# A change to a kernel

A Trainium2 kernel in raw Bass. Each change is traced through the code before it is run; then its result is given, and at the end why.

## The inputs

From the reference program:

~~~python
D_MODEL = 1024
BATCH = 1
SEQ = 256
DEPTH = 2
N_META = 16
EPS = 1e-6
HY_WIDTH = D_MODEL
HY_ORDER = 2
HY_SHORT = 3
HY_BANDS = 16
HY_EMB = 2 * HY_BANDS + 1
HY_FILTER_HIDDEN = 64
HY_DECAY_PCT_SHORT = 0.3
HY_DECAY_PCT_LONG = 1.5
HY_DECAY_TARGET = 1e-2
HY_FILTER_OUT_SCALE = 0.02
LRU_WIDTH = D_MODEL
LRU_BLOCKS = 8
LRU_BLOCK = LRU_WIDTH // LRU_BLOCKS
LRU_CONV = 4
LRU_C = 8.0
LRU_A_MIN = 0.9
LRU_A_MAX = 0.999
RET_HEADS = 4
RET_DK = D_MODEL // RET_HEADS
RET_DV = D_MODEL // RET_HEADS
RET_WIDTH = RET_HEADS * RET_DV
RET_CHUNK = 128
ROPE_BASE = 10000.0
N_BRANCH = 3
BRANCH_WIDTH = D_MODEL
D_FF = ((8 * D_MODEL + 3 * 256 - 1) // (3 * 256)) * 256
OFF_LRU_X = HY_ORDER * HY_WIDTH + HY_WIDTH
OFF_LRU_G = OFF_LRU_X + LRU_WIDTH
OFF_Q = OFF_LRU_G + LRU_WIDTH
OFF_K = OFF_Q + RET_HEADS * RET_DK
OFF_V = OFF_K + RET_HEADS * RET_DK
OFF_G = OFF_V + RET_WIDTH
OFF_MERGE = OFF_G + RET_WIDTH
D_IN = OFF_MERGE + N_BRANCH * D_MODEL
~~~

The reference program's inputs, by name, type and shape:

~~~text
x: float32 [1, 256, 1024]
meta_tokens: float32 [16, 1024]
norm1_g: float32 [2, 1024]
w_in: float32 [2, 1024, 12288]
hy_conv_w: float32 [2, 3, 3072]
hy_conv_b: float32 [2, 3072]
hy_f_w1: float32 [2, 33, 64]
hy_f_b1: float32 [2, 64]
hy_f_w2: float32 [2, 64, 64]
hy_f_b2: float32 [2, 64]
hy_f_w3: float32 [2, 64, 64]
hy_f_b3: float32 [2, 64]
hy_f_freq: float32 [2, 64]
hy_f_wout: float32 [2, 64, 4096]
hy_skip: float32 [2, 2, 1024]
lru_conv_w: float32 [2, 4, 1024]
lru_conv_b: float32 [2, 1024]
lru_gate_w: float32 [2, 2, 2, 8, 128, 128]
lru_gate_b: float32 [2, 2, 2, 1024]
lru_lambda: float32 [2, 2, 1024]
w_branch: float32 [2, 3, 1024, 1024]
w_out: float32 [2, 1024, 1024]
norm2_g: float32 [2, 1024]
ffn_w_gu: float32 [2, 1024, 5632]
ffn_w_down: float32 [2, 2816, 1024]
final_g: float32 [1024]
~~~

## The kernel

This version passes the check below. Parts that the changes do not touch are left out, as marked.

~~~python
from contextlib import ExitStack
import numpy as np
import concourse.bass as bass
from concourse import mybir
P = 128
DEPTH = 2
D_MODEL = 1024
SEQ = 256
N_META = 16
T = SEQ + N_META
EPS = 1e-6
KC = D_MODEL // P
HEADS = 4
D_FF = 2816
FT = D_FF // P
HID = 64
EMB = 33
BANDS = 16
CHUNKS = [(0, 96), (96, 96), (192, 80)]
CM = 96
REM = T - 2 * P
TAIL = 32
ROWS = (P, P, 3 * TAIL)
N_PAT = 3
FW = 2 * 2 * P + N_PAT * P
NF = 512
HALF = 4
RAW = 5
SPL = 4
BANKS = 7
SG = 6
F32 = mybir.dt.float32
F32R = mybir.dt.float32r
ALU = mybir.AluOpType
ACT = mybir.ActivationFunctionType
C_N1, C_N2 = 0, 8
C_HW, C_HB = 16, 88
C_SKIP = 112
C_LW, C_LB = 128, 160
C_GB = 168
C_LAM = 200
N_PAR = 216
C_W1, C_W2, C_W3 = 0, 64, 128
C_B1, C_B2, C_B3, C_FR, C_SGN = 256, 257, 258, 259, 260
N_FIL = 261
def schedule():
    hy = lambda *js: [("hy", j) for j in js]
    lx = lambda *js: [("lx", j) for j in js]
    lg = lambda *js: [("lg", j) for j in js]
    s = [("u", 0)] + hy(16, 17, 18, 19) + [("H",)] + hy(20, 21, 22) + [("Fs", 0, 0)] + hy(23, 0) + [("FK", 0, 0), ("T", 0, 0)] + hy(1, 2) + [("W", 0, 0)] + hy(3) + [("c8",)] + hy(4)
    s += [("I", 0, 0), ("Fs", 0, 1)] + hy(5, 6) + [("FK", 0, 1), ("T", 0, 1)] + hy(7, 8) + [("W", 0, 1)] + hy(9, 10)
    s += [("I", 0, 1), ("Fs", 1, 0)] + hy(11, 12) + [("FK", 1, 0), ("T", 1, 0)] + hy(13, 14) + [("W", 1, 0)]
    s += hy(15) + lx(0, 1) + [("I", 1, 0), ("Fs", 1, 1)] + lx(2, 3) + [("FK", 1, 1), ("T", 1, 1)] + lx(4, 5)
    s += [("W", 1, 1)] + lx(6, 7) + lg(0) + [("I", 1, 1)] + lg(1, 2, 3, 4) + [("LX", 0)] + lg(5, 6) + [("G", 0)] + lg(7)
    m = [(k, 0, j) for j in range(8) for k in ("mg", "mp")] + [("mg", 1, j) for j in range(6)]
    lru = lambda f: [("La", f), 1, ("Lb", f), 2, ("Lc", f), 2, ("Ld", f), 1, ("Le", f), 1, ("Lf", f), 1, ("Lg", f)]
    chain = lru(0) + [("LX", 1), 2, ("G", 1), 1] + lru(1) + [3]
    for c in chain:
        if isinstance(c, tuple):
            s += [c]
# ... lines 61 to 64 left out
        s += [("mp", 1, j)]
        if j + 6 < 8:
            s += [("mg", 1, j + 6)]
    s += [("rq", 0), ("rv", 0), ("qlo", 0), ("rk", 0), ("rg", 0), ("klo", 0)]
    for h in range(HEADS):
        last = h == HEADS - 1
        s += [("RT", h), ("RS", h)]
        s += [("mg", 2, 0), ("mg", 2, 1)] if last else [("rv", h + 1)]
        s += [("RP", h)]
        s += [("mg", 2, 2)] if last else [("rq", h + 1)]
        s += [("RM", h)]
        s += [("mg", 2, 3)] if last else [("qlo", h + 1), ("rk", h + 1)]
        s += [("RV", h)]
        s += [("mg", 2, 4), ("mg", 2, 5)] if last else [("klo", h + 1), ("rg", h + 1)]
    s += [("mp", 2, 0), ("mp", 2, 1), ("mg", 2, 6), ("mg", 2, 7), ("mp", 2, 2), ("ms", 0), ("mp", 2, 3), ("mp", 2, 4),
          ("ms", 1), ("mp", 2, 5), ("mp", 2, 6), ("ms", 2), ("mp", 2, 7), ("ms", 3)]
    for k, n in (("wo", 0), ("dn", 1)):
# ... lines 82 to 115 left out
SPECTRA = [(0, 0), (0, 1), (1, 0), (1, 1), (2, 0)]
def item_jobs(it):
# ... lines 118 to 129 left out
        return [(it, 2)]
    if k in ("RT", "RS"):
        return [((k, it[1], c), 1) for c in range(3)]
    if k in ("u", "La", "Lb", "Lc", "Ld", "Le", "Lf", "Lg", "LX", "qlo", "klo", "ms", "nq", "nf", "c8",
             "H"):
        return []
    return [(it, 1)]
# ... lines 137 to 139 left out
        self.slabs, self.first_slab = [], {}
        self.bank, self.nth = {}, {}
        self.jobs = []
        self.before = {}
# ... lines 144 to 146 left out
        for it in self.items:
# ... lines 148 to 175 left out
    def place(self, it):
        return self.order[it[0]].index(it) + 1
    def jplace(self, job):
        return self.order[("job", job[0])].index(job) + 1
PLAN = Plan()
N_SLAB = len(PLAN.slabs)
NEXT = -(-N_SLAB // (RAW * SPL)) * RAW * SPL
SPLITS = [*range(SPL, N_SLAB), *range(NEXT, NEXT + SPL)]
TOGETHER = {("hy", 16): [("hy", 17), ("hy", 18)],
            ("fg", 0): [("fu", 0), ("fg", 1)]}
U = KC * T * 4
class Signals:
    def __init__(self, sem):
# ... lines 189 to 221 left out
        self.lru_tanh = sem("lru_tanh")
        self.lru_ab = sem("lru_ab")
        self.lru_ix = sem("lru_ix")
        self.lru_th = sem("lru_th")
        self.lru_sq = sem("lru_sq")
        self.lru_b = sem("lru_b")
        self.lru_scan = sem("lru_scan")
        self.lru_sum = sem("lru_sum")
        self.lru_y = sem("lru_y")
        self.l_hi = sem("l_hi")
        self.l_lo = sem("l_lo")
# ... lines 233 to 260 left out
        self.c8_done = sem("c8_done")
# ... lines 262 to 264 left out
def build(nc, h0, slabs, params, filt, wout, fin_g, cfwd, cinv, cfwd_s, cinv_s, rope, decay, window, zfeat, ident_in, out):
    plan = PLAN
    sems = []
    with ExitStack() as ctx:
        def sem(name):
            s = ctx.enter_context(nc.semaphore(name))
            sems.append(s)
            return s
        top = [(nc.sbuf_base + 31) // 32 * 32]
        def at(name, shape, offset, dt=F32):
            size = 4 * int(np.prod(shape[1:]))
            assert offset + size <= nc.sbuf_usable_end, (name, offset, size)
            return nc.alloc_sbuf_tensor_at(name, shape, dt, offset=offset)
        def sb(name, shape, dt=F32):
            t = at(name, shape, top[0], dt)
            top[0] += (4 * int(np.prod(shape[1:])) + 31) // 32 * 32
            return t
# ... lines 282 to 285 left out
        raw = at("raw", [P, RAW, KC * P], top[0] - 4 * RAW * KC * P)
        wh = sb("wh", [P, SPL, KC * P], F32R)
        warm = sb("warm", [P, 1])
        fwd_h = sb("fwd_h", [P, 2, FW], F32R)
        fwd_l = sb("fwd_l", [P, 2, FW], F32R)
        fwd_s = sb("fwd_s", [3 * TAIL, FW], F32R)
        inv_h = sb("inv_h", [P, 2, 2, T], F32R)
        inv_l = sb("inv_l", [P, 2, 2, T], F32R)
        inv_s = sb("inv_s", [P, T], F32R)
        inv_sl = sb("inv_sl", [P // 2, T], F32R)
        cs = sb("cs", [P, 2, T])
        ones = sb("ones", [P, P])
        ident = sb("ident", [P, P])
        zf = sb("zf", [EMB, T])
        par = sb("par", [P, N_PAR])
        fil = sb("fil", [P, N_FIL])
        c8 = sb("c8", [P, 2, 2 * KC])
# ... lines 303 to 305 left out
        ms = sb("ms", [P, T])
# ... lines 307 to 338 left out
        gl = at("gl", [P, KC, T], oL)
        lh = at("lh", [P, KC, T], oE, F32R)
        ll = at("ll", [P, KC, T], oE + U, F32R)
        lth = at("lth", [P, 2, HALF, T], oC)
        lr = at("lr", [P, 2, HALF, T], oD)
        li = at("li", [P, 2, HALF, T], oG)
        la2 = at("la2", [P, 2, HALF, T], U0)
# ... lines 346 to 351 left out
        rv = at("rv", [P, 2, T], o + 8704)
# ... lines 353 to 364 left out
        raw_fwd, raw_inv = at("raw_fwd", [P, 2, FW], oA), at("raw_inv", [P, 2, 2, T], oA + 8 * FW)
        raw_fs, raw_is = at("raw_fs", [3 * TAIL, FW], oA + 32768), at("raw_is", [P, T], oA + 32768 + 4 * FW)
        ps = ctx.enter_context(nc.psum_tensor("ps", [P, BANKS + 1, 512], F32))
# ... lines 368 to 372 left out
        S = Signals(sem)
        def made(job):
            b, n = plan.nth[job]
            return full[b], n
# ... lines 377 to 391 left out
        def rope_place(it):
            return [i for i in plan.items if i[0] in ("rq", "rk")].index(it) + 1
        def slab_used(n):
            if n < plan.first_down:
                job = plan.slab_job[n]
                return (S.pair_slab, job) if isinstance(job, int) else made(job)
            m = n - plan.first_down + 1
            if (8 * m) % FT == 0:
                return made(("dn", 8 * m // FT - 1))
            return down_slab, m - m // 11
        def split_count(n):
            return SPLITS.index(n) + 1
        def last_in_slot(n, slots):
            m = n - slots
            while m >= N_SLAB:
                m -= slots
            return m if m >= 0 else None
        def hy_dst(j):
            return (x1, x2, z)[j // KC][:, j % KC]
        def bank(job, m=P, n=T):
            return ps[0:m, plan.bank[job], 0:n]
        def pair(job):
            b = plan.bank[job]
            return ps[:, b:b + 2, 0:T]
        def load_params(eng, layer):
            return eng.dma_start(par[:], params[bass.ds(layer, 1)].rearrange("a p n -> p (a n)"))
        def load_fil(eng, layer):
            return eng.dma_start(fil[:], filt[bass.ds(layer, 1)].rearrange("a p n -> p (a n)"))
        def load_window(eng, f):
            return eng.dma_start(win[:], window[:, :, f * NF:(f + 1) * NF])
        def load_wout(eng, k):
            return eng.dma_start(wo_t[:], wout[bass.ds(k, 1)].rearrange("a p n -> p (a n)"))
        TWO_PI = 2 * np.pi
        PI_A = 6.28125
        PI_B = float(np.float32(TWO_PI - PI_A))
        PI_C = float(TWO_PI - PI_A - PI_B)
        PI_LE = 3.1415925
        MAGIC = 1.5 * 2.0 ** 23
        def mlp_argument(i, src, link):
            m = HID if i < 2 else P
            a, b, t = marg[0:m, 0], marg[0:m, 1], marg[0:m, 2]
            col = (C_B1, C_B2, C_B3)[i]
            link(nc.vector.tensor_scalar(t, src, fil[0:m, col:col + 1], fil[0:m, C_FR:C_FR + 1], ALU.add, ALU.mult))
            link(nc.vector.tensor_scalar(b, t, 1 / TWO_PI, MAGIC, ALU.mult, ALU.add))
            link(nc.vector.tensor_scalar(b, b, MAGIC, None, ALU.subtract))
            for p_ in (PI_A, PI_B, PI_C):
                link(nc.vector.scalar_tensor_tensor(out=t, in0=b, scalar=-p_, in1=t, op0=ALU.mult, op1=ALU.add))
            return nc.vector.tensor_scalar(a, t, PI_LE, -PI_LE, ALU.min, ALU.max)
        def mlp_sine(i):
            dst = (mact[0:HID, 0], mact[0:HID, 1], hdn_s[:])[i]
            return nc.scalar.activation(dst, marg[0:HID, 0] if i < 2 else marg[:, 0], ACT.Sin)
        def mlp_product(i, dst):
            w = (fil[0:EMB, C_W1:C_W1 + HID], fil[0:HID, C_W2:C_W2 + HID], fil[0:HID, C_W3:C_W3 + P])[i]
            return nc.tensor.matmul(dst[0:HID if i < 2 else P, 0:T], w, mact[0:HID, i - 1] if i else zf[:],
                                    start=True, stop=True)
        def features(link):
            link(nc.vector.memset(hdn_s[HID:P, 0:1], 0.0))
            return nc.vector.tensor_scalar(hdn_d[:], hdn_s[:], fil[:, C_SGN:C_SGN + 1], None, ALU.mult)
        c_h, c_net, c_slab, c_mat, c_rest = sem("c_h"), sem("c_net"), sem("c_slab"), sem("c_mat"), sem("c_rest")
        c_ones, c_sq, c_ms, c_rec, c_rstd = sem("c_ones"), sem("c_sq"), sem("c_ms"), sem("c_rec"), sem("c_rstd")
        c_mlp, c_arg, c_sin, c_feat, c_step = sem("c_mlp"), sem("c_arg"), sem("c_sin"), sem("c_feat"), sem("c_step")
        c_wh, c_wl, c_hi, c_lo = sem("c_wh"), sem("c_wl"), sem("c_hi"), sem("c_lo")
        with nc.Block() as block:
            @block.sync
            def _(sp):
                sp.dma_start(h[:, 0:4], h0[:, 0:4]).then_inc(c_h, 16)
                sp.dma_start(h[:, 4:8], h0[:, 4:8]).then_inc(c_h, 16)
                sp.dma_start(zf[:], zfeat).then_inc(c_net, 16)
                load_fil(sp, 0).then_inc(c_net, 16)
                for n in range(SPL):
                    sp.dma_start(raw[:, n], slabs[n]).then_inc(c_slab, 16)
                sp.dma_start(raw_fwd[:], cfwd).then_inc(c_mat, 16)
                sp.dma_start(raw_inv[:], cinv).then_inc(c_mat, 16)
                sp.dma_start(raw_fs[:], cfwd_s).then_inc(c_mat, 16)
                sp.dma_start(raw_is[:], cinv_s).then_inc(c_mat, 16)
                load_params(sp, 0).then_inc(c_rest, 16)
                load_window(sp, 0).then_inc(c_rest, 16)
                load_wout(sp, 0).then_inc(c_rest, 16)
                sp.dma_start(cs[:], rope).then_inc(c_rest, 16)
                sp.dma_start(ident[:], ident_in).then_inc(c_rest, 16)
                sp.dma_start(finp[:], fin_g).then_inc(c_rest, 16)
                sp.wait_ge(c_rest, 16 * 6)
            @block.scalar
            def _(act):
                act.wait_ge(c_h, 32)
                for j in range(KC):
                    nc.scalar.activation(utmp[:, j], h[:, j], ACT.Square).then_inc(c_sq, 1)
                for i in range(3):
                    act.wait_ge(c_arg, i + 1)
                    mlp_sine(i).then_inc(c_sin, 1)
                act.wait_ge(c_rec, 1)
                nc.scalar.activation(rstd[:], ms[:], ACT.Sqrt).then_inc(c_rstd, 1)
                act.wait_ge(c_slab, 16 * SPL)
                for n in range(SPL):
                    nc.scalar.activation(wh[:, n], raw[:, n], ACT.Copy).then_inc(c_wh, 1)
                act.wait_ge(c_mat, 16 * 4)
                nc.scalar.activation(fwd_h[:], raw_fwd[:], ACT.Copy).then_inc(c_hi, 1)
                nc.scalar.activation(inv_h[:], raw_inv[:], ACT.Copy).then_inc(c_hi, 1)
                nc.scalar.activation(fwd_s[:], raw_fs[:], ACT.Copy).then_inc(c_hi, 1)
                nc.scalar.activation(inv_s[:], raw_is[:], ACT.Copy).then_inc(c_hi, 1)
                act.wait_ge(c_rstd, 1)
                act.wait_ge(c_hi, 4)
            @block.tensor
            def _(pe):
                pe.wait_ge(c_ones, 1)
                for j in range(KC):
                    pe.wait_ge(c_sq, j + 1)
                    ins = nc.tensor.matmul(ps[:, BANKS, 0:T], ones[:], utmp[:, j], start=(j == 0), stop=(j == KC - 1))
                ins.then_inc(c_ms, 1)
                for i in range(3):
                    if i == 0:
                        pe.wait_ge(c_net, 32)
                    else:
                        pe.wait_ge(c_sin, i)
                    mlp_product(i, ps[:, i]).then_inc(c_mlp, 1)
            @block.vector
            def _(dve):
                steps = [0]
                def link(ins):
                    steps[0] += 1
                    ins.then_inc(c_step, 1)
                    dve.wait_ge(c_step, steps[0])
                nc.vector.memset(ones[:], 1.0).then_inc(c_ones, 1)
                dve.wait_ge(c_ms, 1)
                link(nc.vector.tensor_scalar(ms[:], ps[:, BANKS, 0:T], 1.0 / D_MODEL, EPS, ALU.mult, ALU.add))
                for i in range(3):
                    dve.wait_ge(c_mlp, i + 1)
                    mlp_argument(i, ps[0:HID if i < 2 else P, i, 0:T], link).then_inc(c_arg, 1)
                    if i == 0:
                        nc.vector.reciprocal(ms[:], ms[:]).then_inc(c_rec, 1)
                dve.wait_ge(c_sin, 3)
                features(link).then_inc(c_feat, 1)
                for n in range(SPL):
                    dve.wait_ge(c_wh, n + 1)
                    nc.vector.tensor_tensor(wl[:, n], raw[:, n], wh[:, n].bitcast(F32), ALU.subtract).then_inc(c_wl, 1)
                dve.wait_ge(c_hi, 1)
                nc.vector.tensor_tensor(fwd_l[:], raw_fwd[:], fwd_h[:].bitcast(F32), ALU.subtract).then_inc(c_lo, 1)
                dve.wait_ge(c_hi, 2)
                nc.vector.tensor_tensor(inv_l[:], raw_inv[:], inv_h[:].bitcast(F32), ALU.subtract).then_inc(c_lo, 1)
                dve.wait_ge(c_hi, 3)
                mid = slice(TAIL, 2 * TAIL)
                nc.vector.tensor_tensor(fwd_s[mid], raw_fs[mid], fwd_s[mid].bitcast(F32), ALU.subtract).then_inc(c_lo, 1)
                dve.wait_ge(c_hi, 4)
                nc.vector.tensor_tensor(inv_sl[:], raw_is[0:P // 2], inv_s[0:P // 2].bitcast(F32),
                                        ALU.subtract).then_inc(c_lo, 1)
                dve.wait_ge(c_feat, 1)
                dve.wait_ge(c_wl, SPL)
                dve.wait_ge(c_lo, 4)
        def layer_body(layer, block):
            @block.sync
            def _(sp):
                for n in SPLITS:
                    if last_in_slot(n, RAW) is not None:
                        sp.wait_ge(*slab_used(last_in_slot(n, RAW)))
                    row = layer * N_SLAB + (n if n < N_SLAB else N_SLAB + n - NEXT)
                    sp.dma_start(raw[:, n % RAW], slabs[bass.ds(row, 1)].rearrange("a p n -> p (a n)")) \
                        .then_inc(raw_in[n % RAW], 16)
                    if n == plan.first_slab[("fg", 8)]:
                        sp.wait_ge(S.u_f32, 2 * KC)
                        load_params(sp, layer + 1).then_inc(S.par_next, 16)
                        load_fil(sp, layer + 1).then_inc(S.par_next, 16)
                sp.wait_ge(S.par_next, 32)
            @block.gpsimd
            def _(pool):
                n = 0
                for it in plan.items:
                    if it[0] == "W":
                        for c in range(2):
                            t = (tmp_a, tmp_b)[c]
                            pool.wait_ge(S.z_prod, 3 * n + c + 1)
                            nc.gpsimd.tensor_tensor(t[:, 0], t[:, 0], t[:, 1], ALU.subtract).then_inc(S.pq, 1)
                            nc.gpsimd.tensor_tensor(t[:, 2], t[:, 2], t[:, 3], ALU.add).then_inc(S.pq, 1)
                        n += 1
                    if it[0] == "La":
                        f = it[1]
                        pool.wait_ge(S.gate_done, 16 * (f + 1))
                        for d in range(2):
                            nc.gpsimd.tensor_tensor(li[:, d], li[:, d], xc[:, 4 * f:4 * f + 4], ALU.mult).then_inc(S.lru_ix, 1)
                    if it[0] in ("rq", "rk"):
                        a, b = rot["qk".index(it[0][1])]
                        pool.wait_ge(S.rope_ab, rope_place(it))
                        nc.gpsimd.tensor_tensor(a[:, 0], a[:, 0], b[:, 1], ALU.subtract).then_inc(S.rope_f, 1)
                        nc.gpsimd.tensor_tensor(a[:, 1], a[:, 1], b[:, 0], ALU.add).then_inc(S.rope_f, 1)
            @block.scalar
            def _(act):
                steps = [0]
                splits = [0]
                def link(ins):
                    steps[0] += 1
                    ins.then_inc(act_step, 1)
                    act.wait_ge(act_step, steps[0])
                def split_to(n):
                    while splits[0] < len(SPLITS) and SPLITS[splits[0]] < n:
                        m = SPLITS[splits[0]]
                        act.wait_ge(raw_in[m % RAW], 16 * sum(q % RAW == m % RAW for q in SPLITS[:splits[0] + 1]))
                        act.wait_ge(*slab_used(last_in_slot(m, SPL)))
                        nc.scalar.activation(wh[:, m % SPL], raw[:, m % RAW], ACT.Copy).then_inc(slab_hi, 1)
                        splits[0] += 1
                def rnd(dst, src):
                    return nc.scalar.activation(dst, src, ACT.Copy)
                def load_filter(k):
                    act.wait_ge(S.sd_win, 6 * k)
                    act.wait_ge(*made(("Fs", (k - 1) // 2, (k - 1) % 2, 2, 1)))
                    load_window(act, k % 2).then_inc(win_in, 16)
                    load_wout(act, layer * 4 + k).then_inc(win_in, 16)
                c = {}
                def nth(name):
                    c[name] = c.get(name, 0) + 1
                    return c[name]
                for it in plan.items:
                    k = it[0]
                    split_to(plan.first_slab[it] + SPL)
                    if k == "M":
                        act.wait_ge(S.mlp_arg, it[1] + 1)
                        mlp_sine(it[1]).then_inc(S.mlp_sin, 1)
                    if k == "Fs":
                        for n in range(6):
# ... lines 609 to 656 left out
                    if k == "nf":
                        nc.scalar.activation(warm[:], ones[:, 0:1], ACT.Sqrt)
                        act.wait_ge(S.ms_rec, it[1] + 1)
                        nc.scalar.activation(rstd[:], ms[:], ACT.Sqrt).then_inc(S.rstd_done, 1)
                    if k == "u":
                        for j in range(KC):
# ... lines 663 to 676 left out
                    if k == "lg":
                        act.wait_ge(*made(it))
                        if it[1] == 0:
                            act.wait_ge(S.sd_win, 24)
                            act.wait_ge(*made(("Fs", 1, 1, 2, 1)))
                        nc.scalar.activation(gl[:, it[1]], bank(it), ACT.Gelu_apprx_tanh).then_inc(S.lg_done, 1)
                    if k == "LX":
                        f = it[1]
# ... lines 685 to 688 left out
                    if k == "G":
                        f = it[1]
                        if f == 1:
                            act.wait_ge(S.lru_scan, 2)
                        else:
                            act.wait_ge(S.b_lo, KC)
# ... lines 695 to 704 left out
                    if k in ("La", "Lb"):
                        f = it[1]
                        if k == "La":
                            act.wait_ge(S.gate_done, 16 * (f + 1))
                            act.wait_ge(S.c8_done, 2)
                        else:
                            act.wait_ge(S.lru_tanh, 8 * (f + 1))
                        for d in range(2):
                            for n in range(HALF):
                                col = d * KC + HALF * f + n
                                if k == "La":
                                    nc.scalar.activation(lth[:, d, n], lr[:, d, n], ACT.Tanh,
                                                             scale=c8[:, 0, col:col + 1]).then_inc(S.lru_tanh, 1)
                                else:
                                    nc.scalar.activation(lr[:, d, n], lr[:, d, n], ACT.Exp,
                                                             scale=c8[:, 1, col:col + 1]).then_inc(S.lru_ab, 1)
                    if k == "Ld":
                        act.wait_ge(S.lru_th, it[1] + 1)
                        nc.scalar.activation(lth[:], lth[:], ACT.Sqrt).then_inc(S.lru_sq, 1)
                    if k == "Lg":
                        f = it[1]
                        act.wait_ge(S.lru_y, f + 1)
                        rnd(lh[:, 4 * f:4 * f + 4], lth[:, 0]).then_inc(S.l_hi, 1)
                    if k == "mg":
                        s = (plan.place(it) - 1) % SG
# ... lines 730 to 735 left out
                    if k == "rv":
                        split_to(plan.first_slab[it] + 1 + SPL)
                        act.wait_ge(*made(it))
                        if it[1] == 0:
                            act.wait_ge(S.l_lo, 2)
                        nc.scalar.copy(rv[:], pair(it)).then_inc(S.rv_done, 1)
                    if k in ("rq", "rk"):
                        split_to(plan.first_slab[it] + 1 + SPL)
# ... lines 744 to 766 left out
                            act.wait_ge(S.b_lo, KC + it[1])
                        nc.scalar.copy(ry[:], pair(it)).then_inc(S.y_done, 1)
                    if k == "RM":
                        act.wait_ge(S.mean_done, it[1] + 1)
                        nc.scalar.activation(rsq[:], ry[:], ACT.Square).then_inc(S.rsq_done, 1)
                    if k == "RV":
                        act.wait_ge(S.var_rec, it[1] + 1)
                        nc.scalar.activation(rstd[:], ms[:], ACT.Sqrt).then_inc(S.rstd_r, 1)
                        act.wait_ge(S.yb_done, it[1] + 1)
                        rnd(bh[:, 2 * it[1]:2 * it[1] + 2], ry[:]).then_inc(S.b_hi, 1)
# ... lines 777 to 796 left out
            def _(dve):
                steps = [0]
                splits = [0]
                def link(ins):
                    steps[0] += 1
                    ins.then_inc(dve_step, 1)
                    dve.wait_ge(dve_step, steps[0])
                def split_to(n):
                    while splits[0] < len(SPLITS) and SPLITS[splits[0]] < n:
                        m = SPLITS[splits[0]]
                        dve.wait_ge(slab_hi, splits[0] + 1)
                        nc.vector.tensor_tensor(wl[:, m % RAW], raw[:, m % RAW], wh[:, m % SPL].bitcast(F32),
                                                ALU.subtract).then_inc(slab_lo, 1)
                        splits[0] += 1
                def rest(dst, src, hi):
                    return nc.vector.tensor_tensor(dst, src, hi.bitcast(F32), ALU.subtract)
                c = {}
                def nth(name):
                    c[name] = c.get(name, 0) + 1
                    return c[name]
                last3 = slice(2 * TAIL, 3 * TAIL)
                for it in plan.items:
# ... lines 819 to 846 left out
                        def lo(n):
                            cc, x = n // 2, n % 2
                            dve.wait_ge(S.sd_hi, nth("sd_hi"))
                            if cc < 2:
                                rest(sp_l[:, cc, x], tmp_a[:, n % 4], sp_h[:, cc, x]).then_inc(S.sd_lo, 1)
                            else:
                                rest(sd_s[last3, x], tmp_a[last3, n % 4], sd_s[last3, x]).then_inc(S.sd_lo, 1)
# ... lines 854 to 888 left out
                        def lo(cc):
                            for x in range(2):
                                dve.wait_ge(S.pq_hi, nth("pq_hi"))
                                rest(sp_l[:, cc, x], (tmp_a, tmp_b)[cc][:, 2 * x], sp_h[:, cc, x]).then_inc(S.pq_lo, 1)
# ... lines 893 to 928 left out
                    if k == "nf":
                        n = it[1]
                        dve.wait_ge(S.ms_sum, n + 1)
                        link(nc.vector.tensor_scalar(ms[:], ps[:, BANKS, 0:T], 1.0 / D_MODEL, EPS, ALU.mult, ALU.add))
                        nc.vector.reciprocal(ms[:], ms[:]).then_inc(S.ms_rec, 1)
                        if n:
                            split_to(NEXT + SPL)
# ... lines 936 to 948 left out
                    if k == "hy":
# ... lines 950 to 956 left out
                        nc.vector.scalar_tensor_tensor(out=y[:, 0:T - 1], in0=x[:, 1:T], scalar=par[:, col:col + 1],
                                                           in1=y[:, 0:T - 1], op0=ALU.mult, op1=ALU.add).then_inc(S.hy_done, 1)
                    if k == "lx":
                        j = it[1]
# ... lines 961 to 974 left out
                        rest(ll[:, 4 * f:4 * f + 4], xc[:, 4 * f:4 * f + 4], lh[:, 4 * f:4 * f + 4]).then_inc(S.lx_lo, 1)
                    if k == "G":
                        split_to(plan.first_slab[it] + 2 + SPL)
                    if k == "Lc":
                        flat = lambda t: t.rearrange("p a b t -> p (a b t)")
                        dve.wait_ge(S.lru_ab, 8 * (it[1] + 1))
                        link(nc.vector.tensor_tensor(la2[:], lr[:], lr[:], ALU.mult))
                        nc.vector.scalar_tensor_tensor(out=flat(lth[:]), in0=flat(la2[:]), scalar=1.0,
                                                           in1=flat(lth[:]), op0=ALU.add, op1=ALU.mult).then_inc(S.lru_th, 1)
                    if k == "Le":
                        dve.wait_ge(S.lru_sq, it[1] + 1)
                        dve.wait_ge(S.lru_ix, 2 * (it[1] + 1))
                        nc.vector.tensor_tensor(li[:], li[:], lth[:], ALU.mult).then_inc(S.lru_b, 1)
                    if k in ("Le", "Lf"):
                        f, d = it[1], "ef".index(k[1])
                        way = (lambda t: t, lambda t: t[:, ::-1])[d]
                        dve.wait_ge(S.lru_b, f + 1)
                        for n in range(HALF):
                            ins = nc.vector.tensor_tensor_scan(way(la2[:, d, n]), way(lr[:, d, n]), way(li[:, d, n]), 0.0,
                                                               ALU.mult, ALU.add)
                        ins.then_inc(S.lru_scan, 1)
                    if k == "Lg":
                        f = it[1]
                        dve.wait_ge(S.lru_scan, 2 * (f + 1))
                        link(nc.vector.tensor_tensor(lth[:, 0], la2[:, 0], la2[:, 1], ALU.add))
                        nc.vector.tensor_tensor(lth[:, 0], lth[:, 0], gl[:, 4 * f:4 * f + 4], ALU.mult).then_inc(S.lru_y, 1)
                        dve.wait_ge(S.l_hi, f + 1)
                        rest(ll[:, 4 * f:4 * f + 4], lth[:, 0], lh[:, 4 * f:4 * f + 4]).then_inc(S.l_lo, 1)
                    if k == "mp":
                        b, j = it[1:]
# ... lines 1005 to 1010 left out
                        else:
                            dve.wait_ge(S.mp_done, 8 * b)
                            link(nc.vector.tensor_tensor(s, s, bank(it), ALU.mult))
                            nc.vector.tensor_tensor(merged[:, j], merged[:, j], s, ALU.add).then_inc(S.mp_done, 1)
                    if k in ("rq", "rk"):
                        r = rope_place(it)
# ... lines 1017 to 1035 left out
                        def lo(cc):
                            cn = CHUNKS[cc][1]
                            n = nth("sc_lo")
                            dve.wait_ge(S.sc_hi, n)
                            rest(sc_l[0:cn, cc], sc[0:cn, n % 2], sc_h[0:cn, cc]).then_inc(S.sc_lo, 1)
# ... lines 1041 to 1092 left out
                def free(job):
                    for j in plan.before[job]:
                        reader, n = freed(j)
                        pe.wait_ge(reader, n)
                def passes(dst, tiles):
                    n = len(tiles)
                    for i, (sh, sl, mh, ml) in enumerate(tiles):
                        nc.tensor.matmul(dst, sh, mh, start=(i == 0), stop=False)
                        nc.tensor.matmul(dst, sl, mh, start=False, stop=False)
                        ins = nc.tensor.matmul(dst, sh, ml, start=False, stop=(i == n - 1))
                    return ins
                def weight(slab, t):
                    return wh[:, slab % SPL, t * P:(t + 1) * P], wl[:, slab % RAW, t * P:(t + 1) * P]
                def wait_split(n):
                    if n >= SPL:
                        pe.wait_ge(slab_lo, split_count(n))
                def project(dst, xh, xl, ready=None):
                    n = slab_at[0]
                    slab_at[0] += 1
                    wait_split(n)
                    for t in range(KC):
                        if ready:
                            pe.wait_ge(ready[0], ready[1][t])
                        (sh, sl), first = weight(n, t), t == 0
                        nc.tensor.matmul(dst, sh, xh[:, t], start=first, stop=False)
                        nc.tensor.matmul(dst, sl, xh[:, t], start=False, stop=False)
                        ins = nc.tensor.matmul(dst, sh, xl[:, t], start=False, stop=(t == KC - 1))
                    return ins
                def transform(dst, columns, terms):
                    n = len(terms)
                    for i, (vh, vl, vs, at_) in enumerate(terms):
                        cols = slice(columns + at_, columns + at_ + P)
                        for p in range(2):
                            nc.tensor.matmul(dst, fwd_h[:, p, cols], vh(p), start=(i == p == 0), stop=False)
                            nc.tensor.matmul(dst, fwd_l[:, p, cols], vh(p), start=False, stop=False)
                            nc.tensor.matmul(dst, fwd_h[:, p, cols], vl(p), start=False, stop=False)
                        ins = nc.tensor.matmul(dst, fwd_s[:, cols], vs, start=False, stop=(i == n - 1))
                    return ins
# ... lines 1131 to 1317 left out
            def _(dve):
                for j in range(KC):
                    nc.vector.scalar_tensor_tensor(out=utmp[:, j, N_META:T], in0=h[:, j, N_META:T],
                                                   scalar=finp[:, j:j + 1], in1=rstd[:, N_META:T],
                                                   op0=ALU.mult, op1=ALU.mult).then_inc(e_y, 1)
            @block.sync
            def _(sp):
                for q in range(4):
                    sp.wait_ge(e_y, 2 * q + 2)
                    sp.dma_start(out[:, 2 * q:2 * q + 2], utmp[:, 2 * q:2 * q + 2, N_META:T]).then_inc(e_out, 16)
                sp.wait_ge(e_out, 64)
# ... lines 1329 to 1332 left out
    def chunked(a):
        r = np.zeros((CM, 3, *a.shape[1:]), np.float32)
        for c, (c0, cn) in enumerate(CHUNKS):
            r[:cn, c] = a[c0:c0 + cn]
        return r
    def rows(a):
        return np.ascontiguousarray(a[:2 * P].reshape(2, P, -1).transpose(1, 0, 2)).astype(np.float32)
# ... lines 1340 to 1346 left out
    cinv = rows(np.concatenate([ic, is_], 1)).reshape(P, 2, 2, T)
    cinv_s = np.concatenate(2 * [ic[2 * P:], -ic[2 * P:], is_[2 * P:], is_[2 * P:]]).astype(np.float32)
# ... lines 1349 to 1353 left out
    lg = np.log1p(-(2.0 ** (-5.0 - np.arange(HEADS))))
    decay = chunked((np.exp(dist[:, None, :] * lg[None, :, None]) / 16.0))
    tn = (np.arange(T, dtype=np.float32) / np.float32(T - 1)).astype(np.float64)
    lo, hi = np.log(1e-2) / 1.5, np.log(1e-2) / 0.3
# ... lines 1358 to 1364 left out
    zfeat = np.concatenate([tn[:, None], np.cos(w), np.sin(w)], 1).T.astype(np.float32)
# ... lines 1366 to 1371 left out
    slabs = np.empty((DEPTH * N_SLAB + SPL, P, KC, P), f32)
    for l in range(DEPTH):
        tiles = lambda w: w.reshape(w.shape[0] // P, P, w.shape[1] // P, P)
        src = {
            "in": tiles(i["w_in"][l]).transpose(2, 1, 0, 3),
            "branch": np.concatenate([tiles(i["w_branch"][l, b]).transpose(2, 1, 0, 3) for b in range(3)]),
            "out": tiles(i["w_out"][l]).transpose(2, 1, 0, 3),
            "gate": i["lru_gate_w"][l].reshape(4, 4, 2, P, P).transpose(1, 3, 2, 0, 4).reshape(4, P, KC, P),
            "gu": tiles(i["ffn_w_gu"][l]).transpose(2, 1, 0, 3),
# ... lines 1381 to 1408 left out
def kernel(**inputs):
    import concourse.bacc as bacc
    from concourse.bass_utils import run_bass_kernel_spmd as run
    arrays = lay_out({n: np.asarray(v) for n, v in inputs.items()})
    nc = bacc.Bacc("TRN2", target_bir_lowering=False, num_devices=1)
    aps = {n: nc.dram_tensor(n, a.shape, F32, kind="ExternalInput").ap() for n, a in arrays.items()}
    out = nc.dram_tensor("out", (P, KC, SEQ), F32, kind="ExternalOutput").ap()
    build(nc, out=out, **aps)
    r = run(nc, [arrays], core_ids=[0])
    got = r.results[0]["out"]
    return np.ascontiguousarray(got.transpose(2, 1, 0)).reshape(1, SEQ, D_MODEL)
~~~

## The check

Each version is built for the chip and then run in the instruction-level simulator with its race detector on. The run must end, and the outputs must be finite and agree with the reference within bounds. A version can fail by a data race, a semaphore race, a deadlock, NaN or inf, wrong values, a read of memory that it has not written, or a refusal by the build. The simulator fills memory that was never written with NaN and refuses most reads of bytes that still belong to an earlier tile.

## Change 1, to the kernel above

~~~diff
--- before.py
+++ after.py
@@ -51,10 +51,11 @@
     s += [("I", 0, 0), ("Fs", 0, 1)] + hy(5, 6) + [("FK", 0, 1), ("T", 0, 1)] + hy(7, 8) + [("W", 0, 1)] + hy(9, 10)
     s += [("I", 0, 1), ("Fs", 1, 0)] + hy(11, 12) + [("FK", 1, 0), ("T", 1, 0)] + hy(13, 14) + [("W", 1, 0)]
     s += hy(15) + lx(0, 1) + [("I", 1, 0), ("Fs", 1, 1)] + lx(2, 3) + [("FK", 1, 1), ("T", 1, 1)] + lx(4, 5)
-    s += [("W", 1, 1)] + lx(6, 7) + lg(0) + [("I", 1, 1)] + lg(1, 2, 3, 4) + [("LX", 0)] + lg(5, 6) + [("G", 0)] + lg(7)
+    s += [("W", 1, 1)] + lx(6, 7) + lg(0) + [("I", 1, 1)] + lg(1, 2, 3, 4) + [("LX", 0)] + lg(5) + [("LX", 1)] + lg(6) + [("G", 0)] + lg(7)
     m = [(k, 0, j) for j in range(8) for k in ("mg", "mp")] + [("mg", 1, j) for j in range(6)]
-    lru = lambda f: [("La", f), 1, ("Lb", f), 2, ("Lc", f), 2, ("Ld", f), 1, ("Le", f), 1, ("Lf", f), 1, ("Lg", f)]
-    chain = lru(0) + [("LX", 1), 2, ("G", 1), 1] + lru(1) + [3]
+    lru = lambda f: [("La", f), 1, ("Lb", f), ("Lc", f), 3, ("Lt", f), 1, ("Ld", f), 1, ("Le", f), 1, ("Lf", f), ("Lg", f), 2,
+                     ("Lh", f)]
+    chain = lru(0)[:-2] + [1, ("G", 1), ("Lh", 0), 2] + lru(1) + [3]
     for c in chain:
         if isinstance(c, tuple):
             s += [c]
@@ -65,7 +66,7 @@
         s += [("mp", 1, j)]
         if j + 6 < 8:
             s += [("mg", 1, j + 6)]
-    s += [("rq", 0), ("rv", 0), ("qlo", 0), ("rk", 0), ("rg", 0), ("klo", 0)]
+    s += [("rq", 0), ("rv", 0), ("qlo", 0), ("rk", 0), ("klo", 0), ("rg", 0)]
     for h in range(HEADS):
         last = h == HEADS - 1
         s += [("RT", h), ("RS", h)]
@@ -73,9 +74,9 @@
         s += [("RP", h)]
         s += [("mg", 2, 2)] if last else [("rq", h + 1)]
         s += [("RM", h)]
-        s += [("mg", 2, 3)] if last else [("qlo", h + 1), ("rk", h + 1)]
+        s += [("mg", 2, 3)] if last else [("qlo", h + 1), ("rk", h + 1), ("klo", h + 1)]
         s += [("RV", h)]
-        s += [("mg", 2, 4), ("mg", 2, 5)] if last else [("klo", h + 1), ("rg", h + 1)]
+        s += [("mg", 2, 4), ("mg", 2, 5)] if last else [("rg", h + 1)]
     s += [("mp", 2, 0), ("mp", 2, 1), ("mg", 2, 6), ("mg", 2, 7), ("mp", 2, 2), ("ms", 0), ("mp", 2, 3), ("mp", 2, 4),
           ("ms", 1), ("mp", 2, 5), ("mp", 2, 6), ("ms", 2), ("mp", 2, 7), ("ms", 3)]
     for k, n in (("wo", 0), ("dn", 1)):
@@ -130,7 +131,7 @@
         return [(it, 2)]
     if k in ("RT", "RS"):
         return [((k, it[1], c), 1) for c in range(3)]
-    if k in ("u", "La", "Lb", "Lc", "Ld", "Le", "Lf", "Lg", "LX", "qlo", "klo", "ms", "nq", "nf", "c8",
+    if k in ("u", "La", "Lb", "Lc", "Lt", "Ld", "Le", "Lf", "Lg", "Lh", "LX", "qlo", "klo", "ms", "nq", "nf", "c8",
              "H"):
         return []
     return [(it, 1)]
@@ -222,6 +223,8 @@
         self.lru_tanh = sem("lru_tanh")
         self.lru_ab = sem("lru_ab")
         self.lru_ix = sem("lru_ix")
+        self.lru_a2 = sem("lru_a2")
+        self.lru_b1 = sem("lru_b1")
         self.lru_th = sem("lru_th")
         self.lru_sq = sem("lru_sq")
         self.lru_b = sem("lru_b")
@@ -447,23 +450,24 @@
         def features(link):
             link(nc.vector.memset(hdn_s[HID:P, 0:1], 0.0))
             return nc.vector.tensor_scalar(hdn_d[:], hdn_s[:], fil[:, C_SGN:C_SGN + 1], None, ALU.mult)
-        c_h, c_net, c_slab, c_mat, c_rest = sem("c_h"), sem("c_net"), sem("c_slab"), sem("c_mat"), sem("c_rest")
+        c_h, c_net, c_rest = sem("c_h"), sem("c_net"), sem("c_rest")
+        c_slab, c_mat = [sem(f"c_slab{n}") for n in range(SPL)], [sem(f"c_mat{n}") for n in range(4)]
         c_ones, c_sq, c_ms, c_rec, c_rstd = sem("c_ones"), sem("c_sq"), sem("c_ms"), sem("c_rec"), sem("c_rstd")
         c_mlp, c_arg, c_sin, c_feat, c_step = sem("c_mlp"), sem("c_arg"), sem("c_sin"), sem("c_feat"), sem("c_step")
         c_wh, c_wl, c_hi, c_lo = sem("c_wh"), sem("c_wl"), sem("c_hi"), sem("c_lo")
         with nc.Block() as block:
             @block.sync
             def _(sp):
+                sp.dma_start(zf[:], zfeat).then_inc(c_net, 16)
+                load_fil(sp, 0).then_inc(c_net, 16)
                 sp.dma_start(h[:, 0:4], h0[:, 0:4]).then_inc(c_h, 16)
                 sp.dma_start(h[:, 4:8], h0[:, 4:8]).then_inc(c_h, 16)
-                sp.dma_start(zf[:], zfeat).then_inc(c_net, 16)
-                load_fil(sp, 0).then_inc(c_net, 16)
                 for n in range(SPL):
-                    sp.dma_start(raw[:, n], slabs[n]).then_inc(c_slab, 16)
-                sp.dma_start(raw_fwd[:], cfwd).then_inc(c_mat, 16)
-                sp.dma_start(raw_inv[:], cinv).then_inc(c_mat, 16)
-                sp.dma_start(raw_fs[:], cfwd_s).then_inc(c_mat, 16)
-                sp.dma_start(raw_is[:], cinv_s).then_inc(c_mat, 16)
+                    sp.dma_start(raw[:, n], slabs[n]).then_inc(c_slab[n], 16)
+                sp.dma_start(raw_fwd[:], cfwd).then_inc(c_mat[0], 16)
+                sp.dma_start(raw_inv[:], cinv).then_inc(c_mat[1], 16)
+                sp.dma_start(raw_fs[:], cfwd_s).then_inc(c_mat[2], 16)
+                sp.dma_start(raw_is[:], cinv_s).then_inc(c_mat[3], 16)
                 load_params(sp, 0).then_inc(c_rest, 16)
                 load_window(sp, 0).then_inc(c_rest, 16)
                 load_wout(sp, 0).then_inc(c_rest, 16)
@@ -473,37 +477,40 @@
                 sp.wait_ge(c_rest, 16 * 6)
             @block.scalar
             def _(act):
+                def slab_hi_part(n):
+                    act.wait_ge(c_slab[n], 16)
+                    nc.scalar.activation(wh[:, n], raw[:, n], ACT.Copy).then_inc(c_wh, 1)
+                def sine(i):
+                    act.wait_ge(c_arg, i + 1)
+                    mlp_sine(i).then_inc(c_sin, 1)
+                sine(0)
                 act.wait_ge(c_h, 32)
                 for j in range(KC):
                     nc.scalar.activation(utmp[:, j], h[:, j], ACT.Square).then_inc(c_sq, 1)
-                for i in range(3):
-                    act.wait_ge(c_arg, i + 1)
-                    mlp_sine(i).then_inc(c_sin, 1)
+                sine(1)
+                for n in range(SPL):
+                    slab_hi_part(n)
+                sine(2)
+                for n, (hi, src) in enumerate(((fwd_h, raw_fwd), (inv_h, raw_inv), (fwd_s, raw_fs), (inv_s, raw_is))):
+                    act.wait_ge(c_mat[n], 16)
+                    nc.scalar.activation(hi[:], src[:], ACT.Copy).then_inc(c_hi, 1)
                 act.wait_ge(c_rec, 1)
                 nc.scalar.activation(rstd[:], ms[:], ACT.Sqrt).then_inc(c_rstd, 1)
-                act.wait_ge(c_slab, 16 * SPL)
-                for n in range(SPL):
-                    nc.scalar.activation(wh[:, n], raw[:, n], ACT.Copy).then_inc(c_wh, 1)
-                act.wait_ge(c_mat, 16 * 4)
-                nc.scalar.activation(fwd_h[:], raw_fwd[:], ACT.Copy).then_inc(c_hi, 1)
-                nc.scalar.activation(inv_h[:], raw_inv[:], ACT.Copy).then_inc(c_hi, 1)
-                nc.scalar.activation(fwd_s[:], raw_fs[:], ACT.Copy).then_inc(c_hi, 1)
-                nc.scalar.activation(inv_s[:], raw_is[:], ACT.Copy).then_inc(c_hi, 1)
                 act.wait_ge(c_rstd, 1)
                 act.wait_ge(c_hi, 4)
             @block.tensor
             def _(pe):
+                pe.wait_ge(c_net, 32)
+                mlp_product(0, ps[:, 0]).then_inc(c_mlp, 1)
+                pe.wait_ge(c_sin, 1)
+                mlp_product(1, ps[:, 1]).then_inc(c_mlp, 1)
                 pe.wait_ge(c_ones, 1)
                 for j in range(KC):
                     pe.wait_ge(c_sq, j + 1)
                     ins = nc.tensor.matmul(ps[:, BANKS, 0:T], ones[:], utmp[:, j], start=(j == 0), stop=(j == KC - 1))
                 ins.then_inc(c_ms, 1)
-                for i in range(3):
-                    if i == 0:
-                        pe.wait_ge(c_net, 32)
-                    else:
-                        pe.wait_ge(c_sin, i)
-                    mlp_product(i, ps[:, i]).then_inc(c_mlp, 1)
+                pe.wait_ge(c_sin, 2)
+                mlp_product(2, ps[:, 2]).then_inc(c_mlp, 1)
             @block.vector
             def _(dve):
                 steps = [0]
@@ -512,18 +519,20 @@
                     ins.then_inc(c_step, 1)
                     dve.wait_ge(c_step, steps[0])
                 nc.vector.memset(ones[:], 1.0).then_inc(c_ones, 1)
+                def argument(i):
+                    dve.wait_ge(c_mlp, i + 1)
+                    mlp_argument(i, ps[0:HID if i < 2 else P, i, 0:T], link).then_inc(c_arg, 1)
+                argument(0)
+                argument(1)
                 dve.wait_ge(c_ms, 1)
                 link(nc.vector.tensor_scalar(ms[:], ps[:, BANKS, 0:T], 1.0 / D_MODEL, EPS, ALU.mult, ALU.add))
-                for i in range(3):
-                    dve.wait_ge(c_mlp, i + 1)
-                    mlp_argument(i, ps[0:HID if i < 2 else P, i, 0:T], link).then_inc(c_arg, 1)
-                    if i == 0:
-                        nc.vector.reciprocal(ms[:], ms[:]).then_inc(c_rec, 1)
-                dve.wait_ge(c_sin, 3)
-                features(link).then_inc(c_feat, 1)
+                argument(2)
+                nc.vector.reciprocal(ms[:], ms[:]).then_inc(c_rec, 1)
                 for n in range(SPL):
                     dve.wait_ge(c_wh, n + 1)
                     nc.vector.tensor_tensor(wl[:, n], raw[:, n], wh[:, n].bitcast(F32), ALU.subtract).then_inc(c_wl, 1)
+                dve.wait_ge(c_sin, 3)
+                features(link).then_inc(c_feat, 1)
                 dve.wait_ge(c_hi, 1)
                 nc.vector.tensor_tensor(fwd_l[:], raw_fwd[:], fwd_h[:].bitcast(F32), ALU.subtract).then_inc(c_lo, 1)
                 dve.wait_ge(c_hi, 2)
@@ -567,6 +576,19 @@
                         pool.wait_ge(S.gate_done, 16 * (f + 1))
                         for d in range(2):
                             nc.gpsimd.tensor_tensor(li[:, d], li[:, d], xc[:, 4 * f:4 * f + 4], ALU.mult).then_inc(S.lru_ix, 1)
+                    if it[0] == "Lc":
+                        pool.wait_ge(S.lru_ab, 8 * (it[1] + 1))
+                        for d in range(2):
+                            nc.gpsimd.tensor_tensor(la2[:, d], lr[:, d], lr[:, d], ALU.mult).then_inc(S.lru_a2, 1)
+                    if it[0] == "Le":
+                        pool.wait_ge(S.lru_sq, 2 * (it[1] + 1))
+                        nc.gpsimd.tensor_tensor(li[:, 1], li[:, 1], lth[:, 1], ALU.mult).then_inc(S.lru_b1, 1)
+                    if it[0] == "Lg":
+                        f = it[1]
+                        pool.wait_ge(S.lru_scan, 2 * (f + 1))
+                        nc.gpsimd.tensor_tensor(lth[:, 0], la2[:, 0], la2[:, 1], ALU.add).then_inc(S.lru_sum, 1)
+                        pool.wait_ge(S.lru_sum, f + 1)
+                        nc.gpsimd.tensor_tensor(lth[:, 0], lth[:, 0], gl[:, 4 * f:4 * f + 4], ALU.mult).then_inc(S.lru_y, 1)
                     if it[0] in ("rq", "rk"):
                         a, b = rot["qk".index(it[0][1])]
                         pool.wait_ge(S.rope_ab, rope_place(it))
@@ -719,9 +741,10 @@
                                     nc.scalar.activation(lr[:, d, n], lr[:, d, n], ACT.Exp,
                                                              scale=c8[:, 1, col:col + 1]).then_inc(S.lru_ab, 1)
                     if k == "Ld":
-                        act.wait_ge(S.lru_th, it[1] + 1)
-                        nc.scalar.activation(lth[:], lth[:], ACT.Sqrt).then_inc(S.lru_sq, 1)
-                    if k == "Lg":
+                        for d in range(2):
+                            act.wait_ge(S.lru_th, 2 * it[1] + d + 1)
+                            nc.scalar.activation(lth[:, d], lth[:, d], ACT.Sqrt).then_inc(S.lru_sq, 1)
+                    if k == "Lh":
                         f = it[1]
                         act.wait_ge(S.lru_y, f + 1)
                         rnd(lh[:, 4 * f:4 * f + 4], lth[:, 0]).then_inc(S.l_hi, 1)
@@ -767,6 +790,7 @@
                             act.wait_ge(S.b_lo, KC + it[1])
                         nc.scalar.copy(ry[:], pair(it)).then_inc(S.y_done, 1)
                     if k == "RM":
+                        nc.scalar.activation(warm[:], ones[:, 0:1], ACT.Sqrt)
                         act.wait_ge(S.mean_done, it[1] + 1)
                         nc.scalar.activation(rsq[:], ry[:], ACT.Square).then_inc(S.rsq_done, 1)
                     if k == "RV":
@@ -975,29 +999,25 @@
                         rest(ll[:, 4 * f:4 * f + 4], xc[:, 4 * f:4 * f + 4], lh[:, 4 * f:4 * f + 4]).then_inc(S.lx_lo, 1)
                     if k == "G":
                         split_to(plan.first_slab[it] + 2 + SPL)
-                    if k == "Lc":
-                        flat = lambda t: t.rearrange("p a b t -> p (a b t)")
-                        dve.wait_ge(S.lru_ab, 8 * (it[1] + 1))
-                        link(nc.vector.tensor_tensor(la2[:], lr[:], lr[:], ALU.mult))
-                        nc.vector.scalar_tensor_tensor(out=flat(lth[:]), in0=flat(la2[:]), scalar=1.0,
-                                                           in1=flat(lth[:]), op0=ALU.add, op1=ALU.mult).then_inc(S.lru_th, 1)
+                    if k == "Lt":
+                        for d in range(2):
+                            dve.wait_ge(S.lru_a2, 2 * it[1] + d + 1)
+                            nc.vector.scalar_tensor_tensor(out=lth[:, d], in0=la2[:, d], scalar=1.0, in1=lth[:, d],
+                                                           op0=ALU.add, op1=ALU.mult).then_inc(S.lru_th, 1)
                     if k == "Le":
-                        dve.wait_ge(S.lru_sq, it[1] + 1)
-                        dve.wait_ge(S.lru_ix, 2 * (it[1] + 1))
-                        nc.vector.tensor_tensor(li[:], li[:], lth[:], ALU.mult).then_inc(S.lru_b, 1)
+                        dve.wait_ge(S.lru_sq, 2 * it[1] + 1)
+                        dve.wait_ge(S.lru_ix, 2 * it[1] + 1)
+                        nc.vector.tensor_tensor(li[:, 0], li[:, 0], lth[:, 0], ALU.mult).then_inc(S.lru_b, 1)
                     if k in ("Le", "Lf"):
                         f, d = it[1], "ef".index(k[1])
                         way = (lambda t: t, lambda t: t[:, ::-1])[d]
-                        dve.wait_ge(S.lru_b, f + 1)
+                        dve.wait_ge((S.lru_b, S.lru_b1)[d], f + 1)
                         for n in range(HALF):
                             ins = nc.vector.tensor_tensor_scan(way(la2[:, d, n]), way(lr[:, d, n]), way(li[:, d, n]), 0.0,
                                                                ALU.mult, ALU.add)
                         ins.then_inc(S.lru_scan, 1)
-                    if k == "Lg":
+                    if k == "Lh":
                         f = it[1]
-                        dve.wait_ge(S.lru_scan, 2 * (f + 1))
-                        link(nc.vector.tensor_tensor(lth[:, 0], la2[:, 0], la2[:, 1], ALU.add))
-                        nc.vector.tensor_tensor(lth[:, 0], lth[:, 0], gl[:, 4 * f:4 * f + 4], ALU.mult).then_inc(S.lru_y, 1)
                         dve.wait_ge(S.l_hi, f + 1)
                         rest(ll[:, 4 * f:4 * f + 4], lth[:, 0], lh[:, 4 * f:4 * f + 4]).then_inc(S.l_lo, 1)
                     if k == "mp":
~~~

### Trace

1. Hunks, in order.
   - schedule: `("LX", 1)` moves ahead of `lg(6)` and `("G", 0)`. `lru` gains `Lt` and `Lh`. The chain becomes `lru(0)[:-2] + [1, ("G", 1), ("Lh", 0), 2] + lru(1) + [3]`.
   - `klo` moves before `rg` for head 0, and before `RV` in the head loop. `item_jobs` lists `Lt` and `Lh`.
   - Signals: `lru_a2`, `lru_b1`.
   - Preamble: one semaphore per slab and per matrix load. The MLP steps are interleaved with the squares and the splits.
   - Pool gains `Lc` (la2), `Le` (li[:,1]) and `Lg` (lth[:,0]).
   - Scalar: `Ld` per direction, rounding moved to `Lh`, a `warm` Sqrt in `RM`.
   - Vector: `Lt`, half of `Le`, `Lf` on `lru_b1`, `Lh` keeps only the rest.

2. Do the chain's pops still total 22?
   - `m` holds 16 + 6 = 22 items.
   - `lru(0)[:-2]` pops 1+3+1+1+1 = 7. Then come 1, 2, `lru(1)` with 1+3+1+1+1+2 = 9, and 3. That is 22.
   - The old chain gave 8+2+1+8+3 = 22, so the counts agree.
   - The popping loop is left out in part; `c` is taken as the number of items popped.

3. Can the preamble deadlock?
   - PE: product 0 on `c_net` 32, then `c_sin` 1, product 1, squares, `c_ms`, `c_sin` 2, product 2.
   - Scalar: sine 0, squares, sine 1, four slabs, sine 2.
   - Vector: argument 0, argument 1, `c_ms`, argument 2.
   - Sine 1 needs `c_arg` 2, which comes from product 1, which needs `c_sin` 1. Sine 2 needs `c_arg` 3, which needs `c_ms`, which needs eight squares. There is no cycle.
   - `marg` rewritten by argument 1 follows sine 0 through `c_mlp` 2 and `c_sin` 1. Argument 2 follows sine 1 in the same way.
   - The addresses of `marg`, `mact` and `utmp` are left out, so an overlap cannot be judged.

4. Do the split load semaphores hold? Each of `c_slab[n]` and `c_mat[n]` gets one 16 and is waited at 16. This is stricter than a shared counter. The Trainium skill's DMA page says only the full 16 means all the data has landed. `c_net` and `c_h` are waited at their full 32.

5. Pool `Lc`, f = 0.
   - It waits `lru_ab` 8, so all eight Exp writes to `lr` are done, then writes `la2[:,0]` and `la2[:,1]`, and `lru_a2` becomes 1, 2.
   - `Lt` waits `2*it[1] + d + 1` = 1, 2. The `lth` it reads was written by Tanh, and `Lb` waits `lru_tanh` 8 before the Exps, so that is ordered.
   - For f = 1 the waits are 16, then 3 and 4.
   - All operands are SBUF fp32, legal for GpSimd, which must not touch PSUM.

6. Sqrt, product and scan.
   - `Ld` waits `lru_th` 1, 2 and adds `lru_sq` 1, 2.
   - Vector `Le` waits `lru_sq` 1 and `lru_ix` 1, then multiplies `li[:,0]`. Pool waits `lru_sq` 2 and multiplies `li[:,1]`.
   - Pool's own earlier write of `li[:,1]` (`lru_ix` 2) comes before `lru_a2` 1 on Pool. `lru_sq` 2 descends from that through `lru_th`. The same partitions belong to the same Q7 core in both instructions.
   - `Lf` waits `lru_b1` 1. For f = 1 the values are 3 and 4 for `lru_sq`, 3 for `lru_ix`, and 2 for `lru_b1`.

7. Pool `Lg`.
   - `lru_scan` 2 covers both scans, and `lru_sum` 1 separates the add from the multiply on `lth[:,0]`. Vector's read of `lth[:,0]` in `Le` precedes the scans.
   - `Lc` for f = 1 overwrites `la2` after this add, on Pool, behind the `lru_sum` wait.

8. `G` 1 overwrites `lr` and `li`. The line `act.wait_ge(S.lru_scan, 2)` closes that against the scans. Pool's use of `li[:,1]` precedes the second scan through `lru_b1`.

9. `lth` from f = 0 to f = 1. The last uses in f = 0 are Scalar's `rnd(lh[...], lth[:, 0])` and Vector's `rest(ll[:, 4 * f:4 * f + 4], lth[:, 0], lh[...])`, both in `Lh` 0. The next writer is Scalar's `La` 1, `nc.scalar.activation(lth[:, d, n], lr[:, d, n], ACT.Tanh`, whose first four instructions write `lth[:, 0]`. What makes Scalar wait for Vector's read?
   - Vector signals the end of that read with `.then_inc(S.l_lo, 1)`. The printed Scalar wait on `l_lo` is in `rv`, far later.
   - `La` 1 waits `gate_done` 32 and `c8_done` 2. The gates of f = 1 come at item `("G", 1)`, which now stands before `("Lh", 0)`.

10. What ordered this before the change?
   - The old sequence was `Lg` 0, `LX` 1, `G` 1, `La` 1. Vector's `LX` 1 rest, with `.then_inc(S.lx_lo, 1)`, followed its `Lg` 0 rest in program order.
   - The gate matmuls consume that `ll` half, and Scalar's gate results come from them. So `gate_done` 32 implied that the `lth` read was over.
   - With `LX` 1 hoisted before `G` 0, `lx_lo` for f = 1 is raised long before `Lh` 0. The path is gone and no wait replaces it. The PE wait itself is left out, but wherever it stands it can no longer carry `Lh` 0.

11. Do the two popped items restore it? Eight were popped before `G` 1, so after `Lh` 0 come m[8] and m[9], which are `("mg", 0, 4)` and `("mp", 0, 4)`.
   - Let `La` 1 have first slab n. Then `mg` is n-1, `mp` is n, and `G` 1 holds n-3 and n-2 (its `+ 2` in `split_to` points to two slabs).
   - Vector's `split_to(plan.first_slab[it] + 2 + SPL)` at `G` 1 reaches n+2, all before `Lh` 0. PE therefore needs no later Vector split for slabs n-1 and n.
   - Scalar's splits up to `La` 1 reach n+3 and wait `slab_used(n-1)`, which is PE finishing `mg` 4. PE can do that without Vector having reached its `Lh` 0 rest.
   - Bank waits in `free` concern earlier jobs, whose Vector readers (up to `mp` 3) precede `Lh` 0.
   - `mg` 4 is place 5 in a ring of `SG = 6`, so slot reuse should ask nothing here. Six lines of Scalar's `mg` are left out and show no such wait in what is printed.

12. The finding: after `l_hi`, Vector's read of `lth[:, 0]` and Scalar's Tanh writes to the same bytes have no ordering edge. The Trainium skill's overview says the engines run in parallel and synchronise only through semaphores. This is a write-after-read race on `lth`.

13. Remaining places.
   - `la2` at f = 0 now has Pool as first writer. `lru_ab` descends from the gates and so from Vector's `LX` 0, which covers earlier Vector users of that region.
   - `LX` 1 writes `lh[:, 4:8]` and `ll[:, 4:8]` earlier. The region's previous users, and lines in `LX`, are left out.
   - The `warm` Sqrt in `RM` reads `ones` and writes only `warm`.
   - `klo` before `rg`: its bodies are left out.
   - `Lh` 0 overwrites `lh[:, 0:4]` only after the f = 0 gates fed `lru_y`.
   - For f = 1, `lth` has no later LRU writer.

14. Weighing. The arithmetic and the wait counts agree, and no cycle appears. The missing order between Vector's `Lh` 0 rest and Scalar's `La` 1 Tanh exists on every schedule and recurs in each layer. The forecast is a data race on `lth`. The doubt lies in the left-out `mg` lines, which could hold an ordering wait.

Verdict before the run: it fails with a data race (chance of passing: 20 in 100).

### Result

The version failed with a data race.

~~~text
RaceCondition: Single-core race (core 0)
WRITE(lth_104) without proper synchronization with prior op READ(lth_104) which is DVE instruction #370, but this WRITE is only synchronized with DVE instructions through #366.
Prior Instruction I-4095 : DVE TensorTensor wait:S[l_hi]>=1 out=[dt.float32r@ll_103_set:[[2176, 128], [1, 1088]]] in=[dt.float32@lth_104_set:[[2176, 128], [1, 1088]], dt.float32@lh_102_set:[[2176, 128], [1, 1088]]] op=AluOpType.subtract  update:S[l_lo]++1
Current Instruction I-2569 : ACT Activation wait:S[c8_done]>=2 out=[dt.float32@lth_104_set:[[2176, 128], [1, 272]]] in=[dt.float32@lr_105_set:[[2176, 128], [1, 272]], 0, dt.float32@c8_69_set+4:[[32, 128], [1, 1]], 0] func=ActivationFunctionType.Tanh  update:S[lru_tanh]++1
~~~

## Trying a fix

Step 12, resting on steps 9 and 10, found it. I-4095 is Vector's `Lh` 0 rest, DVE #370; I-2569 is Scalar's first `La` 1 Tanh, synchronized only through #366. Hoisting `("LX", 1)` removed the link. Scalar must wait `l_lo` 1 before those Tanhs.

~~~diff
--- before.py
+++ after.py
@@ -730,4 +730,6 @@
                             act.wait_ge(S.gate_done, 16 * (f + 1))
                             act.wait_ge(S.c8_done, 2)
+                            if f:
+                                act.wait_ge(S.l_lo, f)
                         else:
                             act.wait_ge(S.lru_tanh, 8 * (f + 1))
~~~

`l_lo` reaches 1 exactly when Vector's `Lh` 0 rest ends, so all `La` 1 writes to `lth` follow it. That rest needs `l_hi` 1, which Scalar raises earlier in its own stream, and the slab splits up to there need nothing from `La` 1, so no cycle appears. The second increment follows the counted one. The remaining doubt is a hidden race in the left-out `LX`, `rg` and `klo` bodies. Chance of passing: 77 in 100.

The patched version passed the check.

The pass confirms that the wait on `l_lo` orders the pair and locks nothing in this check; the patched version was not run on a chip. It is a cure: Scalar waits for the read itself. It gives up the overlap of Vector's `Lh` 0 rest with Scalar's `La` 1 Tanhs, and keeps both the hoist and the Pool work. The forecast's doubt about left-out bodies did not come true here.

## Why change 1 failed

A wait that starts a read does not show that it ended. `l_hi` starts Vector's read of `lth[:, 0]`; `l_lo` signals its end, and `La` did not wait for it. Before the change, Vector's `LX` 1 rest with `lx_lo` came after the read and likely reached Scalar through the gate matmuls, whose PE lines are left out. The change also put `("Lh", 0)` behind `("G", 1)`, so putting `("LX", 1)` back just before `("G", 1)` would not by itself restore that path. The overview page calls unsynced concurrent access a real hazard. A chip could store a wrong low part in `ll` if a Tanh came first.

The trace in hindsight. The forecast was right, and for the real cause. Step 9 decided it by asking what makes Scalar wait for Vector's read; step 10 found the lost path and step 11 tested the popped items.

One remark in step 4 is loose: the old shared counters were waited at their full 64, so the new waits are not stricter than those; each asks only for its own load, which is enough. The recounts of the deciding steps hold: 22 pops, `gate_done` 32, `lru_scan` 2, m[8] and m[9] as `("mg", 0, 4)` and `("mp", 0, 4)`.

Steps 10 and 11 leaned on left-out PE lines, `freed` and six `mg` lines. The message settles that none of them orders the pair. The patched version's pass clears the remaining doubts of steps 3 and 13 for this check only. Neither the trace nor the runs showed a second fault.

To carry over. When a schedule edit hoists a stage that had followed a read on the same engine, or moves the read behind that stage, check whether the stage's signal was the only thing telling the next writer that the read was over.
